# A change to a kernel

A Trainium2 kernel in raw Bass. Each change is traced through the code before it is run; then its result is given, and at the end why.

## The inputs

From the reference program:

~~~python
D_MODEL = 1024
BATCH = 1
SEQ = 256
DEPTH = 2
N_MIXERS = 2
N_A = (DEPTH + 1) // 2
N_B = DEPTH // 2
EPS = 1e-6
A_HEADS = 4
A_DQK = D_MODEL // 8
A_DV = D_MODEL // 4
A_CHUNK = 64
A_TOK = 2 * A_HEADS * A_DQK + 2 * A_HEADS * A_DV + 2 * A_HEADS
B_HEADS = 16
B_KV_HEADS = 2
B_GROUP = B_HEADS // B_KV_HEADS
B_HD = D_MODEL // 16
B_WINDOW = 128
B_BLOCK = 128
B_TOK = (B_HEADS + 2 * B_KV_HEADS) * B_HD
ROT_DIM = B_HD // 4
ROPE_THETA = 500000.0
N_MEM = 256
M_HEADS = 4
M_HD = D_MODEL // 8
M_Q = M_HEADS * M_HD
A_IN = A_TOK + M_Q
B_IN = B_TOK + M_Q
A_OUT = A_HEADS * A_DV + M_Q
B_OUT = B_HEADS * B_HD + M_Q
D_FF = 256 * ((8 * D_MODEL // 3 + 255) // 256)
DEPTH_2 = 1
CHUNK = 64
SSD_EXPAND = 2
SSD_INNER = SSD_EXPAND * D_MODEL
SSD_HEAD_DIM = 64
SSD_HEADS = SSD_INNER // SSD_HEAD_DIM
SSD_GROUPS = 4
SSD_HPG = SSD_HEADS // SSD_GROUPS
SSD_STATE = 128
SSD_CONV = 4
SSD_XBC = SSD_INNER + 2 * SSD_GROUPS * SSD_STATE
SCONV_DIM = D_MODEL
SCONV_K = 3
def setup_inputs(seed=0):
    out = dict(first_inputs(seed))
    for name, value in second_inputs(seed + 1).items():
        if name != "x":
            out[name + "_2"] = value
    return out
def setup_inputs(seed=0):
    import zlib
    import numpy as np
    out = dict(_drawn_inputs(seed))
    spreads = {}
    factors = {'mem_norm_g': 8.0,
     'ffn2_norm_g': 2.892,
     'xa_q_norm_g': 8.0,
     'xa_k_norm_g': 8.0,
     'a_h_norm_g': 3.782,
     'b_q_norm_g': 8.0,
     'b_k_norm_g': 8.0,
     'b_sinks': 200.0,
     'ssd_conv_b_2': 30.692,
     'norm_mix_w_2': 3.495,
     'd_skip_2': 57.0,
     'ssd_norm_w_2': 41.845,
     'norm_ffn_w_2': 5.353}
    for name, (base, spread) in spreads.items():
        noise = np.random.default_rng([zlib.crc32(name.encode()), seed]).standard_normal(out[name].shape)
        drawn = base * np.exp(spread * noise) if base else spread * noise
        out[name] = __import__('jax').numpy.asarray(drawn.astype(out[name].dtype))
    for name, factor in factors.items():
        out[name] = (out[name] * factor).astype(out[name].dtype)
    return out
~~~

## The kernel

This version passes the check below. Parts that the changes do not touch are left out, as marked.

~~~python
from contextlib import ExitStack
import concourse.bass as bass
import numpy as np
from concourse import mybir
F32 = mybir.dt.float32
F32R = mybir.dt.float32r
I32 = mybir.dt.int32
U16 = mybir.dt.uint16
ALU = mybir.AluOpType
ACT = mybir.ActivationFunctionType
AXX = mybir.AxisListType.X
P = 128
T = 256
D = 1024
DT = D // P
FF = 2816
NI = FF // 256
RING = 3
UNIT = 2048
EPS = 1e-6
NEG = -1e30
A_HD, M_HD, B_HD = 128, 128, 64
A_TOK, A_GATES = 3080, 3072
B_TOK = 1280
# ... lines 25 to 30 stand in the diff
    def __call__(self, step):
        self.n += 1
        assert step not in self.found, step
        self.found[step] = self.n
        return 1
    def at(self, step):
        return self.known[step] if self.known else 1
def plan_units():
    first, opens = {}, []
# ... lines 40 to 46 stand in the diff
    add("mixa_out", "d" * (A_OUT // 256))
    add("ffn1", ffn)
    add("ffn2", ffn)
    add("mixb", "d" * 7)
# ... lines 51 to 65 left out
def build(nc, a, out, known=None):
    U, OPENS = plan_units()
# ... lines 68 to 70 left out
    vec, act_, pe_, pool_, root_ = (counts[e] for e in ("vec", "act", "pe", "pool", "root"))
    with ExitStack() as ctx:
        def sb(name, shape, dt=F32):
            return ctx.enter_context(nc.sbuf_tensor(name, shape, dt))
        def sem(name):
            return ctx.enter_context(nc.semaphore(name))
        w_raw = sb("w_raw", [P, RING, UNIT])
        w_hi = sb("w_hi", [P, RING, UNIT], F32R)
        w_lo = sb("w_lo", [P, RING, UNIT], F32R)
# ... lines 80 to 89 stand in the diff
        ident = sb("ident", [P, P])
        ones = sb("ones", [P, P])
        cols = sb("cols", [P, 3, P])
        mask = sb("mask", [P, 384])
# ... lines 94 to 98 left out
        gain_qk = sb("gain_qk", [P, 2])
        rope = band[:, 384:416].rearrange("p (k t) -> p k t", k=2)
        turn_q, turn_k = (band[:, 416 + 64 * k:480 + 64 * k].rearrange("p (k t d) -> p k t d", k=2, t=2) for k in range(2))
        gain_bq, gain_bk = band[:, 544:608], band[:, 608:672]
# ... lines 103 to 113 stand in the diff
        pos = KB(39, 1).bitcast(I32)[:, 0:2]
        sq_out = tiles(KB(0, 8), D)
        gate_s, h_s = tiles(KB(8, 2)), tiles(KB(10, 2))
# ... lines 117 to 129 left out
        w_split = sem("w_split")
        w_used = sem("w_used")
# ... lines 132 to 137 left out
        a_stored, nm_landed = (sem(n) for n in ("a_stored", "nm_landed"))
        rows_stored = sem("rows_stored")
        rows_landed = [sem(f"rows_landed{k}") for k in range(2)]
        acc_ready = sem("acc_ready")
        turned = sem("turned")
        fin_loaded = sem("fin_loaded")
        x_new = sem("x_new")
        xh_ready, xl_ready = sem("xh_ready"), sem("xl_ready")
# ... lines 146 to 151 stand in the diff
            v = w.rearrange("(k p) c -> p k c", p=P)[:, :, bass.ds(c, 256)]
# ... lines 153 to 162 left out
        def gu_src(f, half, i):
            gate, up, at, _ = FFNS[f]
            rows_ = slice(512 * half, 512 * half + 512)
            return tuple(w[rows_, :].rearrange("(k p) c -> p k c", p=P)[:, :, bass.ds(i * 256 + o, 256)] for w, o in ((gate, 0), (up, at)))
        def down_src(f, i):
            return d_src(FFNS[f][3], i * 256)
# ... lines 169 to 197 left out
        PHASES = [("mem", "mem", None), ("ffn0", "ffn0", None), ("mixa", "mix0", 0.5), ("ffn1", "ffn1", 1.0),
# ... lines 199 to 203 left out
        norm_of = {p[0]: (n, p[1], p[2]) for n, p in enumerate(PHASES)}
# ... lines 205 to 207 left out
        def quarters(n):
            return QUARTERS if n < len(PHASES) - 1 else ((0, 0), (0, 1), (1, 0), (1, 1))
        def quarter(tt, half):
            return ps[:, 2 * half + tt, :]
        def turn_bank(n, k):
            name = PHASES[n][0]
            if n < 2:
                return k // 2
            if name.startswith("ffn"):
                return 6 + k // 2 % 2
            return (4 + (U[{"ssd": "dt"}.get(name, name)] + 2) % RING, STAT)[k // 2 % 2]
        def block_of(n, k):
            if n == 0:
                return ps[:, (0, 1, 2, 3, 6, STAT, 0, 1)[k], (k // 6) * T:(k // 6) * T + T]
            return ps[:, turn_bank(n, k), (k % 2) * T:(k % 2) * T + T]
        def normed_of(n):
            return (xg_hi, xg_lo) if n else (y_hi, y_lo)
        nth = {int(p[0][3:]): k for k, p in enumerate(q for q in PHASES if q[0].startswith("ffn"))}
        a_q, a_k = tiles(KB(0, 4)), tiles(KB(4, 4))
        a_nm, a_v = tiles(KB(8, 4)), tiles(KB(16, 8), D)
        a_e, a_s = tiles(KB(24, 6), 384), tiles(KB(30, 6), 384)
# ... lines 229 to 234 stand in the diff
        u_col = small[:, 0:8]
        GA = [4 + (U["mixa"] + k) % RING for k in range(3)]
        MA = min(GA[2], GA[0])
        PAIRS = ((GA[1], STAT), (GA[2], GA[0]))
        xq_a, xq_arows, xsq_arows = tiles(KB(44, 4)), tiles(KB(36, 4), 512), tiles(KB(40, 4), 512)
        p_a, pt_a = tiles(KB(0, 8)), tiles(KB(8, 8))
# ... lines 241 to 274 left out
        s_gate = {("ga", tt): KB(16 + 4 * tt, 4) for tt in range(2)}
        s_gate.update({("gb", tt): g.rearrange("p a b -> p (a b)") for tt, g in enumerate((s_in, s_cv))})
        s_br = tiles(KB(32, 4), 512)
        s_merged = tiles(KB(36, 8), D)
        r_half = sb("r_half", [P, 2])
        def gate_bank(g, tt):
            return (4 + (U["ga"] + tt) % RING) if g == 0 else (2, 4 + (U["ga"] + 2) % RING)[tt]
        A_BANK = ((0, 3), (1, 2))
        B_BANK = tuple(tuple(4 + (U["sproj"] - k) % RING if k else 7 for k in ks) for ks in ((3, 2), (1, 0)))
        ssd_small = sb("ssd_small", [P, 274])
        dt_bias, a_log = ssd_small[0:32, 0:1], ssd_small[0:32, 1:2]
        d_col, d_all = ssd_small[:, 2:18], ssd_small[:, 18:50]
        dt_col = ssd_small[:, 50:114]
        bias_col = ssd_small[:, 114:210]
        rise_col = ssd_small[:, 210:274].rearrange("p (b h) -> p h b", b=2)
        GB = [4 + (U["mixb"] + k) % RING for k in range(3)]
        Q_BANKS = ((GB[0], GB[1]), (GB[2], STAT))
        TURNS = [(kind, 4 * b + h) for kind, b in (("T", 0), ("S", 2), ("T", 1), ("S", 3), ("T", 2), ("T", 3)) for h in range(4)]
        BANK = {("S", h): (0, 1, 2, 3, GB[0], GB[1], 2, 3)[h] for h in range(8)}
        BANK.update({step: GB[i % 3] for i, step in enumerate(TURNS)})
        def query_r(b):
            return b_r[:, :, 4 * b:4 * b + 4]
        def half(b, h):
# ... lines 298 to 311 left out
        GATED_AT = {12: (0,), 14: (1,), 15: (2,), 17: (3,), 20: (4, 5), 21: (6, 7)}
        SQUARED_AT = {13: (0,), 15: (1,), 16: (2,), 18: (3,), 21: (4, 5), 22: (6, 7)}
        def conv_tile(c):
            return 16 + 2 * c if c < 4 else 2 * (c - 4)
        def bank(u):
            return 4 + u % RING
        def wide(ap, n=2):
            return ap.unsqueeze(1).broadcast_to([ap.shape[0], n, ap.shape[1]])
        A_rows = nc.dram_tensor("ssd_decay_rows", (32, T), F32).ap()
        a_spread = nc.dram_tensor("mixer_rows", (4, T), F32).ap()
        block = ctx.enter_context(nc.Block())
        def mem_quarter(eng, q):
            c = slice(256 * q, 256 * q + 256)
            eng.dma_start(memin[:, :, c], a["mem"][0].rearrange("(k p) d -> p k d", p=P)[:, :, c]).then_inc(mem_loaded[q], 16)
        def key_piece(eng, j):
            dst = w_raw[:, j // 4, 512 * (j % 4):512 * (j % 4) + 512]
            eng.dma_start(dst, a["mem_w_kv"][P * j:P * j + P, 0:512]).then_inc(piece_landed[j // 4, j % 4], 16)
        @block.sync
        def _(sp):
            def load(u, src, i=0, split_cols=False):
                if isinstance(i, int) and u + 6 * i >= NU:
                    return
                if u >= RING:
                    sp.wait_ge(w_split, u - RING + 1 + 6 * i)
                raw = w_raw[:, u % RING, :]
                width = UNIT // len(src)
                for j, part in enumerate(src):
                    if split_cols:
                        dst = raw.rearrange("p (k c) -> p k c", k=4)[:, :, 256 * j:256 * j + 256]
                    else:
                        dst = raw[:, width * j:width * j + width].rearrange("p (k c) -> p k c", k=part.shape[1])
                    sp.dma_start(dst, part).then_inc(piece_landed[u, j] if u < 2 else w_landed[u % RING], 16)
            def load_gates(u, w):
                sp.wait_ge(w_split, u - RING + 1)
                raw = w_raw[:, u % RING, :].rearrange("p (k c) -> p k c", c=256)
                v = w.rearrange("(k p) c -> p k c", p=P)
                sp.dma_start(raw[:, :, 0:32], v[:, :, A_GATES:A_GATES + 32]).then_inc(w_landed[u % RING], 16)
                sp.dma_start(raw[:, :, 32:256], v[:, :, A_GATES + 4:A_GATES + 228]).then_inc(w_landed[u % RING], 16)
# ... lines 350 to 356 stand in the diff
                gate_up(0, 0)
                gate_up(1, 0)
# ... lines 359 to 371 stand in the diff
                sp.wait_ge(pool_done, pool_.at("rows 0"))
                for at, ap, n, tile in vec_rows[2:]:
                    w = ap.shape[1]
                    for c in range(0, P, w):
                        sp.dma_start(rows[at:at + n, tile, c:c + w], ap).then_inc(loaded, 16)
                for j in range(2):
                    sp.dma_start(gate_bias[:, j:j + 1], a["a_gate_b"][0][4 * j:4 * j + 4].unsqueeze(1)).then_inc(loaded, 16)
# ... lines 379 to 396 left out
            def mixa():
# ... lines 398 to 413 left out
            def mixb():
# ... lines 415 to 422 left out
            def ssd():
# ... lines 424 to 472 left out
        def _(pool):
# ... lines 474 to 491 left out
            def mixb():
# ... lines 493 to 496 left out
            def mixa():
# ... lines 498 to 508 left out
            def ssd():
# ... lines 510 to 522 left out
            def ffn(f):
                base = (NI - 1) * nth[f]
                def cut(i):
                    for tt in range(2):
                        pool.wait_ge(ffn_h, 2 * (NI * nth[f] + i) + tt + 1)
                        pool.tensor_copy(h_words[:, :, tt::2], h_s[:, tt].bitcast(U16).rearrange("p (b c w) -> p w b c", w=2, c=P)).then_inc(ffn_cut, 1)
                def join(i):
# ... lines 530 to 541 stand in the diff
                elif name in ("mixa", "mixb", "ssd"):
                    {"mixa": mixa, "mixb": mixb, "ssd": ssd}[name]()
        @block.scalar
        def _(act):
            roots = [0]
            def round_(u, i=0):
                if isinstance(i, int) and u + 6 * i >= NU:
                    return
                act.wait_ge(w_landed[u % RING], 32 * (u // RING + (u % RING == 2)) + 64 * i)
                if u >= RING:
                    act.wait_ge(w_used, u - RING + 1 + 6 * i)
                act.activation(w_hi[:, u % RING, :], w_raw[:, u % RING, :], ACT.Copy).then_inc(w_rounded, 1)
# ... lines 554 to 601 left out
            def ffn(f, n, gain):
# ... lines 603 to 605 left out
                else:
# ... lines 607 to 614 left out
                    for j in range(2):
                        act.wait_ge(pe_done, pe_.at("M kT"))
                        act.activation(mem_k[:, 2 * j:2 * j + 2], tiles(ps[:, j, :]), ACT.Copy).then_inc(act_done, act_(f"M kT {j}"))
                if f:
# ... lines 619 to 654 stand in the diff
                def columns(k):
                    act.wait_ge(pe_done, pe_.at(f"M turn {k // 2}"))
                    act.activation(y_hi[:, k], block_of(n, k), ACT.Identity, scale=col(gain, k)).then_inc(xh_ready, 1)
                for j, ks in enumerate(KEY_ORDER):
# ... lines 659 to 666 left out
                for tt in range(2):
                    act.wait_ge(rs_vec, root_.at(f"norm {n}") + 3)
                    act.wait_ge(w_used, u + 2)
                    act.activation(key_rows[:, 512 * tt:512 * tt + 512], ps[:, 4 + tt, :], ACT.Identity,
                                   scale=mem_r[:, tt:tt + 1]).then_inc(act_done, act_(f"M k {tt}"))
# ... lines 672 to 694 left out
            def mixa(n, gain):
# ... lines 696 to 1022 left out
        def _(dve):
            roots = [0]
            def split(u, i=0):
                if isinstance(i, int) and u + 6 * i >= NU:
                    return
                s = u % RING
                dve.wait_ge(w_rounded, u + 1 + 6 * i)
                dve.tensor_tensor(w_lo[:, s, :], w_raw[:, s, :], w_hi[:, s, :].bitcast(F32),
                                  ALU.subtract).then_inc(w_split, 1)
# ... lines 1032 to 1107 left out
            def evac(dst, u, i=0, scale=1.0, r=None, at=None):
                dve.wait_ge(w_used, u + 1 + 6 * i)
                dve.scalar_tensor_tensor(out=dst, in0=tiles(ps[:, bank(u) if at is None else at, :]), scalar=scale, in1=wide(rstd[:, :] if r is None else r),
                                         op0=ALU.mult, op1=ALU.mult).then_inc(drained[u % RING], 1)
            def ffn(f, n, gain, factor):
                u = U[f"ffn{f}"]
                if f:
                    norm(n, gain, factor, u)
# ... lines 1116 to 1163 stand in the diff
                    dve.wait_ge(xh_ready, k + 1)
                    dve.scalar_tensor_tensor(out=y_lo[:, k], in0=block_of(n, k), scalar=col(gain, k), in1=y_hi[:, k].bitcast(F32),
                                             op0=ALU.mult, op1=ALU.subtract).then_inc(xl_ready, 1)
                for j, ks in enumerate(KEY_ORDER):
# ... lines 1168 to 1199 left out
            def rope_angles():
# ... lines 1201 to 1206 left out
                for j, shift in ((1, 0.0), (0, 0.25)):
# ... lines 1208 to 1217 left out
                    src = ang
# ... lines 1219 to 1413 left out
                        dve.tensor_tensor(b_s[:, h % 8], ps[:, BANK["S", h], 0:384], window[:, :], ALU.add).then_inc(vec_done, vec(f"B s {h}"))
# ... lines 1415 to 1635 left out
                            dve.scalar_tensor_tensor(out=s_merged[:, tt, 512 * g:512 * g + 512], in0=s_gate["ga", tt][:, 512 * g:512 * g + 512], scalar=1.0,
                                                     in1=ps[:, A_BANK[g][tt], :], op0=ALU.add, op1=ALU.mult).then_inc(vec_done, vec(f"S am {g} {tt}"))
# ... lines 1638 to 1770 left out
        def _(pe):
            def block_passes(dst, wsl, w_at, xh, xl, start, stop, inc=None):
                s = wsl
                hi, lo = w_hi[:, s, w_at:w_at + P], w_lo[:, s, w_at:w_at + P]
# ... lines 1775 to 1778 left out
            def row_passes(dst, xh, xl, s, at, start, stop, width=512, tile=None):
                hi, lo = w_hi[:, s, at:at + width], w_lo[:, s, at:at + width]
                if tile is not None:
                    pe.wait_ge(xh_ready, tile + 1)
                pe.matmul(dst, xh, hi, start=start, stop=False, skip_group_check=True)
                pe.matmul(dst, xh, lo, start=False, stop=False, skip_group_check=True)
                if tile is not None:
                    pe.wait_ge(xl_ready, tile + 1)
                return pe.matmul(dst, xl, hi, start=False, stop=stop, skip_group_check=True)
            def g_unit(u, i=0, X=None, kt0=0, offs=(0, P), into=None, norm=None, opens=True, ready=None):
                s, b = u % RING, 4 + (u if into is None else into) % RING
                xh, xl = X or (xg_hi, xg_lo)
                pe.wait_ge(w_split, u + 1 + 6 * i)
                if opens and fills[u] > 1:
                    pe.wait_ge(drained[s], fills[u] - 1 + 2 * i)
                order = [(n, off, k) for n, off in enumerate(offs) for k in range(8)]
                if norm is not None:
# ... lines 1796 to 1810 left out
            def norm_pair(u, norm):
# ... lines 1812 to 1823 left out
                for h in range(2):
                    ks = range(4 * h, 4 * h + 4)
# ... lines 1826 to 1863 left out
            def gate_up(u, half_, it=0, norm=None, first=None):
                s = u % RING
                pe.wait_ge(w_split, u + 1 + 6 * it)
                for tt in range(2):
                    if first is not None:
                        pe.wait_ge(ffn_h, first + tt)
                    for k in range(4):
                        kt = 4 * half_ + k
                        tok = slice(tt * P, tt * P + P)
                        last = row_passes(ps[:, 4 + tt, :], xg_hi[:, kt, tok], xg_lo[:, kt, tok], s, 512 * k, kt == 0, kt == 7,
                                          tile=8 * norm + kt if norm is not None and tt == 0 else None)
                    if half_ and tt == 0:
                        last.then_inc(ffn_gu, 1)
                    if norm is not None and norm > 1 and half_ == 0 and tt == 0:
                        turn(norm, 2)
                        turn(norm, 3)
                last.then_inc(w_used, 1)
# ... lines 1881 to 1890 left out
            def d_unit(u, it=0, Y=None, y0=0, start=False, norm=None, hidden=None):
                s = u % RING
                yh, yl = Y or (y_hi, y_lo)
                pe.wait_ge(w_split, u + 1 + 6 * it)
                for j, (tt, h) in enumerate(quarters(norm or 0)):
                    tok = slice(tt * P, tt * P + P)
                    if j == 3 and norm == len(PHASES) - 1:
                        pe.wait_ge(vec_done, vec.at("F partial"))
                        for c, dst in ((0, quarter(tt, h)[:, 0:256]), (256, ps[:, STAT, 0:256])):
                            for k in range(2):
                                last = row_passes(dst, yh[:, y0 + k, tok], yl[:, y0 + k, tok], s, k * D + 512 * h + c,
                                                  c == 256 and k == 0, k == 1, width=256)
                            if c == 0:
                                last.then_inc(acc_ready, 1)
                        continue
                    for k in range(2):
                        last = row_passes(quarter(tt, h), yh[:, y0 + k, tok], yl[:, y0 + k, tok], s, k * D + 512 * h,
                                          start and k == 0, k == 1)
                    if norm is not None and j < 3:
                        last.then_inc(acc_ready, 1)
                    if norm is not None and norm < len(PHASES) - 1 and j in (1, 2):
                        turn(norm, j - 1)
                    if hidden and j == 1:
                        hidden()
                last.then_inc(w_used, 1)
# ... lines 1916 to 1928 left out
            def ffn(f, n):
# ... lines 1930 to 1942 left out
                def hidden(i):
                    pe.wait_ge(ffn_h, 2 * (NI * nth[f] + i) + 2)
                    for fb in range(2):
# ... lines 1946 to 1974 stand in the diff
                    if j:
                        row_unit(u + 3, (6, 7), (y_hi, y_lo), 4, False, True)
                    else:
                        for k in range(4):
                            if k < 2:
                                pe.wait_ge(vec_done, vec.at(f"split half {u + 2}"))
# ... lines 1981 to 2385 left out
    half = B_HD // 8
# ... lines 2387 to 2401 left out
~~~

## The check

Each version is built for the chip and then run in the instruction-level simulator with its race detector on. The run must end, and the outputs must be finite and agree with the reference within bounds. A version can fail by a data race, a semaphore race, a deadlock, NaN or inf, wrong values, a read of memory that it has not written, or a refusal by the build. The simulator fills memory that was never written with NaN and refuses most reads of bytes that still belong to an earlier tile. The race detector takes semaphore waits and drains, with what follows from them, as order. Queue order serves between TensorE's matmuls and transposes, except in the row-tile case below; on another engine it does not order a compute instruction's write after an earlier compute instruction's read, whatever the distance. It also counts as data races, when nothing orders them, two engines on one PSUM bank and 32-partition quadrant, reads included; two matmuls from different row tiles of one tiling mode into one bank and quadrant; and two Pool instructions in which different Q7 cores both read or both write the same 16 partitions, the cores being counted from each operand's start partition. A wait on an engine's compute instruction covers its earlier compute instructions. Most reads of SBUF or PSUM bytes last written under another tensor's name are refused, padding included.

## Change 1, to the kernel above

~~~diff
--- before.py
+++ after.py
@@ -25,6 +25,13 @@
 A_OUT = 1536
 SSD_XBC, SSD_DT, SSD_SB, SSD_SC, SSD_SX, SSD_GA, SSD_GB = 2048, 5120, 5152, 6176, 7200, 8224, 9248
 SETS = {"lnexp": "natural_log_exp_and_others", "silu": "silu_and_others", "exp": "exp_and_others"}
+PAIR = 7
+def gate_at(i, half):
+    if i < PAIR + 2:
+        return half if i == 0 else 3 * PAIR + 1 if i == PAIR + 1 else 3 * i - 1 + half
+    return 3 * i - (3 if i == PAIR + 2 else 2) + half
+def down_at(i):
+    return 3 * i + (4 if i < PAIR - 1 else 5 if i < PAIR + 1 else 3)
 class Count:
     def __init__(self, known):
         self.n, self.known, self.found = 0, known, {}
@@ -40,7 +47,7 @@
     def add(name, pattern):
         first[name] = len(opens)
         opens.extend(c == "g" for c in pattern)
-    ffn = "d" * (3 * NI)
+    ffn = "d" * (3 * NI - 1)
     add("mem", "dddd")
     add("ffn0", ffn)
     add("mixa", "ggggg" + "d" * 10)
@@ -80,10 +87,11 @@
         x = sb("x", [P, 2, D])
         xg_hi = sb("xg_hi", [P, DT, T], F32R)
         xg_lo = sb("xg_lo", [P, DT, T], F32R)
+        y_at = nc.sbuf_base
         y_hi = sb("y_hi", [P, 16, T], F32R)
         y_lo = sb("y_lo", [P, 16, T], F32R)
-        rstd = sb("rstd", [P, T])
-        r2 = sb("r2", [P, T])
+        row_r = sb("row_r", [P, 2, T])
+        rstd, r2 = row_r[:, 0], row_r[:, 1]
         norms = sb("norms", [P, 12])
         mem_r = sb("mem_r", [P, 2])
         ssq, rn_v, rn_y, rn_t, rcol = norms[:, 0:4], norms[:, 4:6], norms[:, 6:8], norms[:, 8:10], norms[:, 10:12]
@@ -103,11 +111,16 @@
         small = sb("small", [P, 64])
         mem_k = sb("mem_k", [P, 4, T])
         mem_v = sb("mem_v", [P, 2, 512])
+        scr_at = nc.sbuf_base
         scr = sb("scr", [P, 14336])
+        y_raw = nc.alloc_sbuf_tensor_at("y_raw", [P, 32, T], F32, offset=y_at)
+        scr_r = nc.alloc_sbuf_tensor_at("scr_r", [P, 14336], F32R, offset=scr_at)
         ps = ctx.enter_context(nc.psum_tensor("ps", [P, 8, 512], F32))
         STAT = 7
         def KB(at, size):
             return scr[:, int(at * 256):int((at + size) * 256)]
+        def KBR(at, size):
+            return scr_r[:, int(at * 256):int((at + size) * 256)]
         def tiles(ap, n=T):
             return ap.rearrange("p (k t) -> p k t", t=n)
         rows, early = tiles(KB(12, 1.5), P), KB(13.5, 0.5)[0:24]
@@ -146,6 +159,7 @@
         squared, stat_done = sem("squared"), sem("stat_done")
         rs_vec, rs_act = sem("rs_vec"), sem("rs_act")
         ffn_gu, ffn_silu, ffn_h, ffn_ht, ffn_hh, ffn_hl = (sem(n) for n in ("ffn_gu", "ffn_silu", "ffn_h", "ffn_ht", "ffn_hh", "ffn_hl"))
+        t_landed = [sem(f"t_landed{k}") for k in range(4)]
         ffn_cut, ffn_back, ffn_joined = (sem(n) for n in ("ffn_cut", "ffn_back", "ffn_joined"))
         vec_done, act_done, pe_done, pool_done = (sem(n) for n in ("vec_done", "act_done", "pe_done", "pool_done"))
         def g_src(w, c):
@@ -229,6 +243,16 @@
         a_o = tiles(KB(36, 8), D)
         a_den = KB(24, 1)
         a_rows = tiles(KB(48, 8))
+        flat = "p k t -> p (k t)"
+        t_lo = [y_hi[:, 4:12].rearrange(flat), y_lo[:, 4:12].rearrange(flat), KBR(0, 8), KBR(24, 8)]
+        t_raw = [y_raw[:, 4:12].rearrange(flat), y_raw[:, 20:28].rearrange(flat), KB(0, 8), KB(24, 8)]
+        t_hi = [KBR(at, 8) for at in (32, 32, 40, 40)]
+        T1, T3, T2, T4 = range(4)
+        x_sum = tiles(KB(40, 8))
+        s_raw, s_lo = tiles(KB(48, 8), 512), tiles(KBR(48, 8), 512)
+        s_hi = [y[:, at:at + 2].rearrange(flat) for y in (y_hi, y_lo) for at in (12, 14)]
+        snap = [KB(22, 2), KB(12, 2), KB(14, 2), row_r.rearrange("p k t -> p (k t)")]
+        M1, U2, U3, M5 = range(4)
         GI, GF, GL, LOGF, CUM, GU, GM, GE = range(8)
         a_h = tiles(KB(24, 8), D)
         a_squares = tiles(KB(44, 8))
@@ -350,7 +374,13 @@
             def ffn(f):
                 u = U[f"ffn{f}"]
                 def gate_up(half, i):
-                    load(u + (3 * i - 1 if i else 0) + half, gu_src(f, half, i), split_cols=True)
+                    load(u + gate_at(i, half), gu_src(f, half, i), split_cols=True)
+                def down(i):
+                    load(u + down_at(i), down_src(f, i))
+                def block(k, half):
+                    j, part = half, gu_src(f, *((0, PAIR), (0, PAIR + 1), (1, PAIR + 1), (1, PAIR))[k])[half]
+                    dst = t_raw[k].rearrange("p (k c) -> p k c", k=4)[:, :, 256 * j:256 * j + 256]
+                    sp.dma_start(dst, part).then_inc(t_landed[k], 16)
                 def turn_back(i):
                     sp.wait_ge(ffn_cut, 2 * ((NI - 1) * nth[f] + i) + 2)
                     sp.dma_start_transpose(out=h_back, in_=h_sent).then_inc(ffn_back, 16)
@@ -359,13 +389,34 @@
                 gate_up(0, 1)
                 if f == 0:
                     small_inputs()
-                for i in range(1, NI):
+                for i in range(1, PAIR):
                     gate_up(1, i)
-                    load(u + 3 * i + 1, down_src(f, i - 1))
+                    down(i - 1)
+                    if i < 5:
+                        block(i - 1, 0)
+                    gate_up(0, i + 1)
+                    turn_back(i - 1)
+                    if i < 5:
+                        block(i - 1, 1)
+                gate_up(1, PAIR)
+                gate_up(1, PAIR + 1)
+                down(PAIR - 1)
+                turn_back(PAIR - 1)
+                gate_up(0, PAIR + 2)
+                gate_up(1, PAIR + 2)
+                down(PAIR)
+                down(PAIR + 1)
+                turn_back(PAIR)
+                if PAIR + 3 < NI:
+                    gate_up(0, PAIR + 3)
+                turn_back(PAIR + 1)
+                for i in range(PAIR + 3, NI):
+                    gate_up(1, i)
+                    down(i - 1)
                     if i < NI - 1:
                         gate_up(0, i + 1)
                     turn_back(i - 1)
-                load(u + 3 * NI - 1, down_src(f, NI - 1))
+                down(NI - 1)
                 if f == 4:
                     sp.dma_start(fin_gain, a["final_norm_w_2"].partition_broadcast(P)).then_inc(fin_loaded, 16)
             def small_inputs():
@@ -530,12 +581,31 @@
                     pool.wait_ge(ffn_back, 16 * (base + i + 1))
                     pool.tensor_copy(KB(20, 2).bitcast(U16).rearrange("p (b t w) -> p w b t", w=2, t=P),
                                      h_back.rearrange("p (w b) t -> p w b t", w=2)).then_inc(ffn_joined, 1)
+                def x_sums():
+                    pool.wait_ge(xl_ready, 8 * (norm_of[f"ffn{f}"][0] + 1))
+                    for k in range(0, 8, 2):
+                        pool.tensor_tensor(x_sum[:, k:k + 2], xg_hi[:, k:k + 2].bitcast(F32), xg_lo[:, k:k + 2].bitcast(F32),
+                                           ALU.add).then_inc(pool_done, pool_(f"X {f} {k}"))
+                def s_sums():
+                    a11, a12, a21, a22 = (x_sum[:, 4 * h:4 * h + 4, P * tt:P * tt + P] for tt in range(2) for h in range(2))
+                    s1, s2, s3, s4 = (tiles(s_raw[:, j], P) for j in range(4))
+                    pool.wait_ge(pool_done, pool_.at(f"X {f} 6"))
+                    pool.tensor_tensor(s1, a21, a22, ALU.add).then_inc(pool_done, pool_(f"S1 {f}"))
+                    pool.tensor_tensor(s3, a11, a21, ALU.subtract).then_inc(pool_done, pool_(f"S3 {f}"))
+                    pool.wait_ge(pool_done, pool_.at(f"S1 {f}"))
+                    pool.tensor_tensor(s2, s1, a11, ALU.subtract).then_inc(pool_done, pool_(f"S2 {f}"))
+                    pool.wait_ge(pool_done, pool_.at(f"S2 {f}"))
+                    pool.tensor_tensor(s4, a12, s2, ALU.subtract).then_inc(pool_done, pool_(f"S4 {f}"))
                 cut(0)
                 join(0)
                 for i in range(1, NI - 1):
                     cut(i)
                     pool.wait_ge(ffn_hl, NI * nth[f] + i)
                     join(i)
+                    if i == 1:
+                        x_sums()
+                    if i == 2:
+                        s_sums()
             for name, _, _ in PHASES[:-1]:
                 if name.startswith("ffn"):
                     ffn(int(name[3:]))
@@ -619,36 +689,92 @@
                     root(rn_y, rn_v)
                     act.preload_act_table_set(SETS["silu"])
                 act.wait_ge(rs_vec, root_.at(f"norm {n}") + 3)
-                def silu(g, i, tt, it=0):
-                    if tt == 0:
-                        act.wait_ge(ffn_gu, NI * nth[f] + i + 1)
-                    else:
-                        act.wait_ge(w_used, g + 2 + 6 * it)
-                    act.activation(gate_s[:, tt], ps[:, 4 + tt, 0:256], ACT.Silu, scale=rcol[:, tt:tt + 1]).then_inc(ffn_silu, 1)
+                def silu(i, tt, src=None):
+                    if src is None:
+                        if tt == 0:
+                            act.wait_ge(ffn_gu, (NI - 2) * nth[f] + (i + 1 if i < PAIR else i - 1))
+                        else:
+                            act.wait_ge(w_used, u + gate_at(i, 1) + 1)
+                    if i and i + NI * nth[f]:
+                        act.wait_ge(ffn_h, 2 * (NI * nth[f] + i - 1) + tt + 1)
+                    act.activation(gate_s[:, tt], ps[:, 4 + tt, 0:256] if src is None else src[:, 0:256], ACT.Silu, scale=rcol[:, tt:tt + 1]).then_inc(ffn_silu, 1)
                 def hidden_high(i, p):
                     act.wait_ge(ffn_joined, (NI - 1) * nth[f] + i + 1)
                     act.activation(y_hi[:, 2 * p:2 * p + 2], h_t, ACT.Copy).then_inc(ffn_hh, 1)
-                def step(g, i, p, it=0, last=False):
-                    round_(g + 2, it)
-                    hidden_high(i - 1, 1 - p)
-                    round_(g + 3, it)
+                def step(i, last=False):
+                    v = u + gate_at(i, 0)
+                    round_(v + 2)
+                    hidden_high(i - 1, (i - 1) % 2)
+                    if i == 4:
+                        t_high(T1, f"T1 {f}")
+                    if i == 5:
+                        s_high()
+                    round_(v + 3)
                     for tt in range(2):
-                        silu(g, i, tt, it)
-                    round_(g + 4, it)
+                        silu(i, tt)
+                    if i == 5:
+                        t_high(T2, f"T2 {f}")
+                    round_(v + 4)
                     if last:
                         act.wait_ge(ffn_ht, nth[f] + 1)
-                        act.activation(y_hi[:, 2 * p:2 * p + 2], tiles(ps[:, 6, :]), ACT.Copy).then_inc(ffn_hh, 1)
-                silu(u, 0, 0)
+                        act.activation(y_hi[:, 2 * (i % 2):2 * (i % 2) + 2], tiles(ps[:, 6, :]), ACT.Copy).then_inc(ffn_hh, 1)
+                def t_high(k, made):
+                    act.wait_ge(vec_done, vec.at(made))
+                    if k == T2:
+                        act.wait_ge(pool_done, pool_.at(f"S4 {f}"))
+                    act.activation(t_hi[k], t_raw[k], ACT.Copy).then_inc(act_done, act_(f"T hi {f} {k}"))
+                def s_high():
+                    act.wait_ge(pool_done, pool_.at(f"S4 {f}"))
+                    for j in range(4):
+                        act.activation(s_hi[j], s_raw[:, j], ACT.Copy).then_inc(act_done, act_(f"S hi {f} {j}"))
+                def taken(k, bank_):
+                    act.activation(snap[k], ps[:, bank_, :], ACT.Copy).then_inc(act_done, act_(f"snap {f} {k}"))
+                def pair():
+                    n = u + gate_at(PAIR, 0)
+                    round_(n + 2)
+                    act.wait_ge(w_used, n + 1)
+                    taken(M1, 6)
+                    act.wait_ge(pe_done, pe_.at(f"M5 {f}"))
+                    t_high(T3, f"T3 {f}")
+                    taken(M5, 7)
+                    act.wait_ge(pe_done, pe_.at(f"M6 {f}"))
+                    taken(U2, 6)
+                    t_high(T4, f"T4 {f}")
+                    hidden_high(PAIR - 1, (PAIR - 1) % 2)
+                    round_(n + 3)
+                    round_(n + 4)
+                    act.wait_ge(vec_done, vec.at(f"C11 {f}"))
+                    silu(PAIR, 0, snap[M1])
+                    round_(n + 5)
+                    act.wait_ge(pe_done, pe_.at(f"M7 {f}"))
+                    taken(U3, 6)
+                    act.wait_ge(vec_done, vec.at(f"C21 {f}"))
+                    silu(PAIR, 1, snap[U3])
+                    silu(PAIR + 1, 0, snap[U2])
+                    silu(PAIR + 1, 1, snap[M5])
+                    i = PAIR + 2
+                    round_(n + 6)
+                    hidden_high(i - 2, i % 2)
+                    round_(n + 7)
+                    for tt in range(2):
+                        silu(i, tt)
+                    hidden_high(i - 1, (i - 1) % 2)
+                    round_(n + 8)
+                    round_(n + 9)
+                silu(0, 0)
                 round_(u + 3)
-                silu(u, 0, 1)
-                step(u + 2, 1, 1)
-                step(u + 5, 2, 0)
+                silu(0, 1)
+                step(1)
+                step(2)
                 if f == 1:
                     act.wait_ge(vec_done, vec.at("sine 0"))
                     for j in range(2):
                         act.activation(rope[:, j], rope[:, j], ACT.Sin).then_inc(act_done, act_(f"rope {j}"))
-                for i in range(3, NI):
-                    step(u + 3 * i - 1, i, i % 2, last=i == NI - 1)
+                for i in range(3, PAIR):
+                    step(i)
+                pair()
+                for i in range(PAIR + 3, NI):
+                    step(i, last=i == NI - 1)
             def mem(n, gain):
                 u = U["mem"]
                 act.wait_ge(vec_done, vec.at("mem gain"))
@@ -1116,48 +1242,112 @@
                 token_root(n)
                 if f == 0:
                     split(u + 2)
-                def product(i):
-                    for tt in range(2):
-                        dve.wait_ge(ffn_silu, 2 * (NI * nth[f] + i) + tt + 1)
-                        dve.scalar_tensor_tensor(out=h_s[:, tt], in0=ps[:, 4 + tt, 256:512], scalar=rcol[:, tt:tt + 1], in1=gate_s[:, tt],
-                                                 op0=ALU.mult, op1=ALU.mult).then_inc(ffn_h, 1)
+                def product(i, tt, src=None):
+                    dve.wait_ge(ffn_silu, 2 * (NI * nth[f] + i) + tt + 1)
+                    if i > PAIR:
+                        dve.wait_ge(ffn_cut, 2 * ((NI - 1) * nth[f] + i - 1) + tt + 1)
+                    dve.scalar_tensor_tensor(out=h_s[:, tt], in0=ps[:, 4 + tt, 256:512] if src is None else src[:, 256:512], scalar=rcol[:, tt:tt + 1],
+                                             in1=gate_s[:, tt], op0=ALU.mult, op1=ALU.mult).then_inc(ffn_h, 1)
                 def hidden_low(i, p, h=None):
                     dve.wait_ge(ffn_hh, NI * nth[f] + i + 1)
                     dve.tensor_tensor(y_lo[:, 2 * p:2 * p + 2], h_t if h is None else h, y_hi[:, 2 * p:2 * p + 2].bitcast(F32),
                                       ALU.subtract).then_inc(ffn_hl, 1)
                 extra = rope_angles() if f == 1 else iter(())
-                def step(g, i, p, it=0, more=False, last=False):
-                    split(g + 2, it)
+                def step(i, more=False, last=False):
+                    v, p = u + gate_at(i, 0), i % 2
+                    split(v + 2)
                     hidden_low(i - 1, 1 - p)
                     if more:
                         next(extra, None)
-                    split(g + 3, it)
-                    product(i)
+                    if i == 3:
+                        t_sum(T1, T3, T1, "T1")
+                    if i == 4:
+                        t_sum(T3, T2, T3, "T3")
+                    if i == 5:
+                        t_sum(T4, T4, T2, "T4")
+                    if i == 6:
+                        t_low(T2)
+                    split(v + 3)
+                    for tt in range(2):
+                        product(i, tt)
                     if more:
                         next(extra, None)
                     if last:
                         hidden_low(i, p, tiles(ps[:, 6, :]))
-                    split(g + 4, it)
+                    if i == 4:
+                        t_sum(T2, T2, T1, "T2")
+                    if i == 5:
+                        t_low(T1)
+                    if i == 6:
+                        s_low_()
+                    split(v + 4)
                     if more:
                         next(extra, None)
-                product(0)
+                def t_sum(out, first, second, name):
+                    for k in (first, second):
+                        dve.wait_ge(t_landed[k], 32 * (nth[f] + 1))
+                    if name != "T1":
+                        dve.wait_ge(vec_done, vec.at({"T3": f"T1 {f}", "T2": f"T3 {f}", "T4": f"T2 {f}"}[name]))
+                    dve.tensor_tensor(t_raw[out], t_raw[first], t_raw[second],
+                                      ALU.subtract).then_inc(vec_done, vec(f"{name} {f}"))
+                def t_low(k):
+                    dve.wait_ge(act_done, act_.at(f"T hi {f} {k}"))
+                    dve.tensor_tensor(t_lo[k], t_raw[k], t_hi[k].bitcast(F32), ALU.subtract).then_inc(vec_done, vec(f"T lo {f} {k}"))
+                def s_low_():
+                    for j in range(4):
+                        dve.wait_ge(act_done, act_.at(f"S hi {f} {j}"))
+                        dve.tensor_tensor(s_lo[:, j], s_raw[:, j], s_hi[j].bitcast(F32), ALU.subtract).then_inc(vec_done, vec(f"S lo {f} {j}"))
+                def pair():
+                    n = u + gate_at(PAIR, 0)
+                    split(n + 2)
+                    t_low(T3)
+                    t_low(T4)
+                    dve.wait_ge(w_used, n + 2)
+                    dve.wait_ge(act_done, act_.at(f"snap {f} {M1}"))
+                    dve.tensor_tensor(snap[M1], ps[:, 4, :], snap[M1], ALU.add).then_inc(vec_done, vec(f"C11 {f}"))
+                    hidden_low(PAIR - 1, (PAIR - 1) % 2)
+                    split(n + 3)
+                    product(PAIR, 0, snap[M1])
+                    dve.wait_ge(w_used, n + 3)
+                    dve.wait_ge(act_done, act_.at(f"snap {f} {U2}"))
+                    dve.tensor_tensor(snap[U2], ps[:, 7, :], snap[U2], ALU.add).then_inc(vec_done, vec(f"C12 {f}"))
+                    split(n + 4)
+                    dve.wait_ge(act_done, act_.at(f"snap {f} {U3}"))
+                    dve.tensor_tensor(snap[M5], snap[U3], snap[M5], ALU.add).then_inc(vec_done, vec(f"C22 {f}"))
+                    dve.wait_ge(pe_done, pe_.at(f"M4 {f}"))
+                    dve.wait_ge(vec_done, vec.at(f"C22 {f}"))
+                    dve.tensor_tensor(snap[U3], ps[:, 5, :], snap[U3], ALU.add).then_inc(vec_done, vec(f"C21 {f}"))
+                    product(PAIR, 1, snap[U3])
+                    product(PAIR + 1, 0, snap[U2])
+                    product(PAIR + 1, 1, snap[M5])
+                    split(n + 5)
+                    i = PAIR + 2
+                    split(n + 6)
+                    hidden_low(i - 2, i % 2)
+                    split(n + 7)
+                    for tt in range(2):
+                        product(i, tt)
+                    hidden_low(i - 1, (i - 1) % 2)
+                    split(n + 8)
+                    split(n + 9)
+                product(0, 0)
+                product(0, 1)
                 split(u + 3)
-                step(u + 2, 1, 1, more=f == 1)
+                step(1, more=f == 1)
                 if f == 0:
                     dve.wait_ge(pe_done, pe_.at("vectors"))
                     dve.tensor_copy(cols[:, 0, N_EARLY:], ps[:, STAT, N_EARLY:P]).then_inc(vec_done, vec("cols 0"))
                     dve.tensor_copy(cols[:, 1:, :], ps[:, STAT, P:3 * P].rearrange("p (a b) -> p a b", a=2)).then_inc(vec_done, vec("cols"))
                     dve.wait_ge(vec_done, vec.at("cols"))
                     gains()
-                step(u + 5, 2, 0, more=True)
+                step(2, more=True)
                 for _ in extra:
                     pass
-                bodies = (NI - 3) // 2
-                with dve.Fori(0, bodies - 1) as b:
-                    step(u + 8, 2 * b + 3, 1, b)
-                    step(u + 11, 2 * b + 4, 0, b)
-                step(u + 8 + 6 * (bodies - 1), NI - 2, 1)
-                step(u + 11 + 6 * (bodies - 1), NI - 1, 0, last=True)
+                for i in range(3, PAIR):
+                    step(i)
+                pair()
+                for i in range(PAIR + 3, NI):
+                    step(i, last=i == NI - 1)
             def mem(n, gain, factor):
                 u = U["mem"]
                 def columns(k):
@@ -1946,29 +2136,60 @@
                         for tt in range(2):
                             last = pe.transpose(ps[:, 6, fb * T + tt * P:fb * T + tt * P + P], h_s[:, tt, fb * P:fb * P + P], ident[:, :])
                     last.then_inc(ffn_ht, 1)
-                def down(v, i, p, it=0, **kw):
+                def down(i, **kw):
                     pe.wait_ge(ffn_hl, NI * nth[f] + i + 1)
-                    d_unit(v, it, y0=2 * p, **kw)
+                    d_unit(u + down_at(i), y0=2 * (i % 2), **kw)
                 def taken(i):
                     return 2 * (NI * nth[f] + i) + 1
-                for i in (1, 2):
-                    gate_up(u + 3 * i - 1, 0, first=taken(i - 1))
-                    gate_up(u + 3 * i, 1)
+                def block(bank_, xh, xl, hi, lo, start):
+                    for k in range(4):
+                        c = slice(512 * k, 512 * k + 512)
+                        pe.matmul(ps[:, bank_, :], xh[:, k], hi[:, c], start=start and k == 0, stop=False, skip_group_check=True)
+                        pe.matmul(ps[:, bank_, :], xh[:, k], lo[:, c], start=False, stop=False, skip_group_check=True)
+                        last = pe.matmul(ps[:, bank_, :], xl[:, k], hi[:, c], start=False, stop=k == 3, skip_group_check=True)
+                    return last
+                def weights(v):
+                    pe.wait_ge(w_split, v + 1)
+                    return w_hi[:, v % RING], w_lo[:, v % RING]
+                def x_block(tt, half_):
+                    return tuple(x_[:, 4 * half_:4 * half_ + 4, P * tt:P * tt + P] for x_ in (xg_hi, xg_lo))
+                def t_block(k):
+                    pe.wait_ge(vec_done, vec.at(f"T lo {f} {k}"))
+                    return t_hi[k], t_lo[k]
+                def s_block(j):
+                    pe.wait_ge(vec_done, vec.at(f"S lo {f} {j}"))
+                    return tiles(s_hi[j], P), tiles(s_lo[:, j], P)
+                def pair():
+                    n = u + gate_at(PAIR, 0)
+                    block(6, *x_block(0, 0), *weights(n), True).then_inc(w_used, 1)
+                    block(7, *s_block(0), *t_block(T1), True).then_inc(pe_done, pe_(f"M5 {f}"))
+                    pe.wait_ge(act_done, act_.at(f"snap {f} {M1}"))
+                    block(6, *s_block(1), *t_block(T2), False).then_inc(pe_done, pe_(f"M6 {f}"))
+                    pe.wait_ge(ffn_h, taken(PAIR - 1) + 1)
+                    block(4, *x_block(0, 1), *weights(n + 1), True).then_inc(w_used, 1)
+                    pe.wait_ge(act_done, act_.at(f"snap {f} {M5}"))
+                    block(7, *s_block(3), *weights(n + 2), False).then_inc(w_used, 1)
+                    pe.wait_ge(act_done, act_.at(f"snap {f} {U2}"))
+                    block(6, *s_block(2), *t_block(T3), False).then_inc(pe_done, pe_(f"M7 {f}"))
+                    block(5, *x_block(1, 1), *t_block(T4), True).then_inc(pe_done, pe_(f"M4 {f}"))
+                    down(PAIR - 1)
+                    pe.wait_ge(vec_done, vec.at(f"C21 {f}"))
+                    gates(PAIR + 2)
+                    down(PAIR)
+                    down(PAIR + 1)
+                def gates(i, first=None):
+                    gate_up(u + gate_at(i, 0), 0, first=first)
+                    gate_up(u + gate_at(i, 1), 1)
+                for i in range(1, PAIR):
+                    gates(i, taken(i - 1))
                     if f == 0 and i == 1:
                         pe.wait_ge(act_done, act_.at("M kT 1"))
-                    down(u + 3 * i + 1, i - 1, (i - 1) % 2, start=i == 1)
-                bodies = (NI - 3) // 2
-                with pe.Fori(0, bodies - 1) as b:
-                    for j in range(2):
-                        gate_up(u + 8 + 3 * j, 0, b, first=taken(2 * b + 2 + j))
-                        gate_up(u + 9 + 3 * j, 1, b)
-                        down(u + 10 + 3 * j, 2 * b + 2 + j, j, b)
-                v = u + 6 * (bodies - 1)
-                for j in range(2):
-                    gate_up(v + 8 + 3 * j, 0, first=taken(NI - 3 + j))
-                    gate_up(v + 9 + 3 * j, 1)
-                    down(v + 10 + 3 * j, NI - 3 + j, j, hidden=(lambda: hidden(NI - 1)) if j else None)
-                down(u + 3 * NI - 1, NI - 1, 0, norm=n + 1)
+                    down(i - 1, start=i == 1)
+                pair()
+                for i in range(PAIR + 3, NI):
+                    gates(i, taken(i - 1))
+                    down(i - 1, hidden=(lambda: hidden(NI - 1)) if i == NI - 1 else None)
+                down(NI - 1, norm=n + 1)
             def mem(n):
                 u = U["mem"]
                 def value_unit(j):
~~~

### Trace

1. Hunks in order.
 - Constants: `PAIR = 7`, `gate_at`, `down_at`, giving unit offsets inside a feed-forward phase.
 - `plan_units`: `ffn = "d" * (3 * NI - 1)`, one unit fewer per phase.
 - Allocation: `row_r` replaces `rstd` and `r2`. `y_raw` and `scr_r` are laid over `y_hi`/`y_lo` and `scr`. `KBR` is added.
 - Semaphores `t_landed[0..3]`.
 - Views `t_lo`, `t_raw`, `t_hi`, `x_sum`, `s_raw`, `s_lo`, `s_hi`, `snap`.
 - SP: loads go by `gate_at`/`down_at`; `block` fetches four weight blocks.
 - Pool: `x_sums`, `s_sums`.
 - Act: `silu(i, tt, src)`, `t_high`, `s_high`, `taken`, `pair`.
 - DVE: `product(i, tt, src)`, `t_sum`, `t_low`, `s_low_`, `pair`; the loop is unrolled.
 - PE: `block`, `pair`, `gates`, `down(i)`; banks 4 to 7.

2. Unit numbering, by hand. FF = 2816, so NI = 11 and a phase owns offsets 0..31.
 - `gate_at`: i=0 gives 0,1. i=1 gives 2,3. i=6 gives 17,18. i=7 gives 20,21. i=8 gives 22. i=9 gives `3*9 - 3` = 24,25. i=10 gives `3*10 - 2` = 28,29.
 - `down_at`: i=0 gives 4, i=5 gives 19, i=6 gives 18+5 = 23, i=7 gives 26, i=8 gives 24+3 = 27, i=9 gives 30, i=10 gives 30+3 = 33.
 - The offsets 0..30 are covered once each. Offset 31 is covered by nothing, and 33 lies outside the phase. The old code gave the last down projection its own number, `u + 3 * NI - 1` (32 of 33 units); the new formula has no such case.

3. Does any line correct the last number? SP ends with `down(NI - 1)`, which is `load(u + down_at(i), down_src(f, i))`, so it loads u+33. PE ends with `down(NI - 1, norm=n + 1)`, which is `d_unit(u + down_at(i), ...)`, also u+33. Act and DVE go by `v = u + gate_at(10, 0)` = u+28 and handle v+2, v+3, v+4 = u+30, u+31, u+32. Act and DVE therefore expect a unit u+31 that SP never loads.

4. Real values in the first phase. `add("mem", "dddd")` puts ffn0 at u = 4, and the next phase starts at 36.
 - SP: `load(37)` waits `w_split >= 35`, which split(34) provides (unit 34 is `down(9)`). Its bytes go to slot 37 % 3 = 1.
 - Act, `step(10, last=True)`: round_(34), then `hidden_high(9, 1)`, then round_(35). That waits `w_landed[2] >= 32 * (35 // 3 + 1)` = 384.
 - Slot 2 holds units 2, 5, ..., 32: eleven units of 32, which is 352. The twelfth would be unit 35. `t_landed` is a separate set, so the block DMAs do not add to it.
 - The next unit for slot 2 is 38, whose load waits `w_split >= 36`, which means split(35). DVE's split(35) waits `w_rounded >= 36`, which is act's round_(35).
 The cycle is act on SP's load 38, SP on DVE, DVE on act. Act never reaches `silu(10, ...)`, DVE stops at split(35), and PE stops in the gate units of i=10 or later; d_unit(37) would need `w_split >= 38`. The hang is in ffn0 and does not depend on timing.

5. Could SP cause something else first? Its mixa lines are left out. If they load 36 and 37 by `load`, 36 waits for 34 and 37 waits for 35, both already met. A second pair of DMAs then goes into slot 1 on top of the d10 load with no wait between. The Trainium skill's DMA page says that two DMAs on the same queue are not ordered in their writes, so this would be an unordered write pair just before the stall. It depends on unseen lines, while the cycle of step 4 does not.

6. Is the first block DMA safe in ffn0? `block(0, 0)` follows `down(0)` = load(8), which waits `w_split >= 6`, so unit 5 is split. round_(5) needed `w_used >= 3`, so units 0..2 are used. The DMA writes `y_raw[:, 4:12]`, which are tiles 4, 6, 8, 10 of `y_hi`. In mem, `row_unit(u + 3, (6, 7), (y_hi, y_lo), 4, False, True)` apparently reads tiles from 4 up with unit 3, and that unit is covered only by `w_used >= 4`. DVE's position at split(5) relative to a wait on unit 3 is left out, so this stays open. The same question applies after mixa, whose sixth out unit would read tiles 6 and 7.

7. Pair, PE side, with n = u+20. M1 goes to bank 6 from unit n, M5 to bank 7, and M6 adds into bank 6 after `snap M1`. Bank 4 waits `taken(PAIR - 1) + 1`, so product 6 has read both banks 4 and 5. M3 adds into bank 7 after `snap M5`, M7 into bank 6 after `snap U2`, and M4 opens bank 5. `w_used` rises in order n, n+1, n+2, then down(6) = n+3. Gates of i=9 wait for `C21`, which comes after C11 and C12 on DVE, so banks 4, 5 and 7 have been read. Closed.

8. In-place aliases. `t_low` reads `t_raw[k]` and writes `t_lo[k]` on the same bytes elementwise, under the name PE then reads. T1 and T3 share `KBR(32, 8)`: `t_high(T3)` comes after `M5`, which read T1. T2 and T4 share `KBR(40, 8)`: T4 comes after `M6`. `x_sum` lies under T2's high part, and `t_high` waits for `S4`. Closed.

9. Landing counts. Each `t_landed[k]` gets two DMAs of 16 per phase, matching `32 * (nth[f] + 1)`. `ffn_gu` gets 9 per phase (i = 0..6, 9, 10), matching `(NI - 2) * nth[f]` with i-1 after the pair. Closed.

10. Space: `row_r` has the same bytes as its predecessors, the two aliases add none, and the shapes flatten to 2048 or 512. No refusal is visible.

11. Weighing. The certain fault is the last down unit numbered 33 instead of 31, so act's round_(35) waits for 384 against 352. It is met on every schedule at the end of ffn0. The possible faults are the block DMA over mem's normalised tiles and the doubled slot-1 load; both hang on unseen lines and would be reported as data races. The forecast is a hang, with a data race as the alternative.

Verdict before the run: it deadlocks (chance of passing: 3 in 100).

### Result

The version failed with a data race.

~~~text
RaceCondition: Single-core race (core 0)
WRITE(y_raw_49) without proper synchronization with prior op READ(y_hi) which is PE instruction #122, but this WRITE is only synchronized with PE instructions through #120. The current op is SDMA packets on HWDGE queue of SP (qSPDynamicHW) engines 0,1,2,3,4,5,6,7,8,9,10,11,12,13,14,15 (#47 on engine 0).
Prior Instruction I-6383 :  PE Matmult out=[dt.float32@ps_set+3072:[[4096, 128], [1, 512]]] in=[dt.float32r@w_lo_set:[[6144, 128], [1, 512]], dt.float32r@y_hi_set+1024:[[4096, 128], [1, 128]]] start_tensor_calc=False stop_tensor_calc=False tile_size=(128, 128) tile_position=(0, 0) 
Current Instruction I-108 :  SP DMACopy out=[dt.float32@y_raw_49_set+1024:[[8192, 128], [512, 4], [1, 256]]] in=[dt.float32@in_ffn1_w_in_dram_set+1792:[[5632, 128], [720896, 4], [1, 256]]] queue=qSPDynamicHW mode=Copy oob_is_err=True cce_op=AluOpType.bypass single_packet=False ant_dge_precooked=True  update:S[t_landed0]+=16
~~~

## Trying a fix

Step 6 left this fault open. The later write is `block(0, 0)`, SP's copy to `y_raw` +1024 with `t_landed0`. The earlier read is PE #122 of tile 4 of `y_hi`, while SP is ordered only through #120. The repair makes each block wait for `w_used` at `u`. Step 4's number 33 becomes 31.

~~~diff
--- before.py
+++ after.py
@@ -32,5 +32,5 @@
     return 3 * i - (3 if i == PAIR + 2 else 2) + half
 def down_at(i):
-    return 3 * i + (4 if i < PAIR - 1 else 5 if i < PAIR + 1 else 3)
+    return 3 * i + (4 if i < PAIR - 1 else 5 if i < PAIR + 1 else 3 if i < NI - 1 else 1)
 class Count:
     def __init__(self, known):
@@ -381,4 +381,5 @@
                     j, part = half, gu_src(f, *((0, PAIR), (0, PAIR + 1), (1, PAIR + 1), (1, PAIR))[k])[half]
                     dst = t_raw[k].rearrange("p (k c) -> p k c", k=4)[:, :, 256 * j:256 * j + 256]
+                    sp.wait_ge(w_used, u)
                     sp.dma_start(dst, part).then_inc(t_landed[k], 16)
                 def turn_back(i):
~~~

`w_used` at `u` counts every unit before the phase, so the last readers of tiles 4 to 11 are done, in ffn0 and in later phases. Those units need nothing that SP issues after the wait, so no cycle appears. With 31 the offsets 0 to 31 are each loaded once, in order. No space is added. The risk is scratch under `KB(0, 8)`, `KB(24, 8)` or `x_sum` that left-out lines, such as the rope angles, still use. Chance of passing: 66 in 100.

The patched version failed with a data race.

~~~text
PsumBankConflict: PSUM bank conflict (core 0): PE WRITE(ps) and the earlier Activation READ(ps) both use PSUM bank 5, partitions 0-31, and nothing orders them: the earlier instruction is Activation instruction #189 and engine PE is only synchronized with Activation instructions through #186. Two engines may not access one 2048-byte PSUM bank within the same 32-partition quadrant at the same time, reads included and whether or not their bytes overlap (here partitions 0-127 on Activation and 0-127 on PE): the bank is one single-ported RAM per partition and the hardware does not arbitrate. On trn2 the NEFF runs to completion and NRT reports TRAINIUM_NC_ERROR_TYPE_PSUM_COLLISION (NRT_EXEC_COMPLETED_WITH_ERR, code 1004), a colliding read can return corrupted data and a colliding Activation or DVE write is mostly dropped; measured for every pairing of a PE write, an Activation read or write and a DVE read or write in one block, clean across quadrants and across banks. Order the two with a semaphore wait, or put them on different banks. (neuron-cc's scheduler fences such pairs, in a pass co
~~~

### A second try, on top of the first

The first fault is gone; one it hid now shows. The message, cut at its end, says that PE writes bank 5 while Activation #189 reads it, PE being ordered only through #186. Likely place: mixa. With 32 units per `ffn`, `U["mixa"]` fell from 37 to 36, so `GA` went from 5, 6, 4 to 4, 5, 6. `MA = min(GA[2], GA[0])` is still 4. If left-out lines use `MA` and its neighbour, 4 and 5 were `GA[2]` and `GA[0]`; now 5 is `GA[1]`, a bank of the other pair. The line at fault is `ffn = "d" * (3 * NI - 1)`. A repair has to restore phase starts modulo `RING`, also for `ssd`. Returning to `3 * NI` does so for every left-out line. The added unit carries B22 again, and M3 takes its last two steps from it.

~~~diff
--- before.py
+++ after.py
@@ -30,7 +30,7 @@
     if i < PAIR + 2:
         return half if i == 0 else 3 * PAIR + 1 if i == PAIR + 1 else 3 * i - 1 + half
-    return 3 * i - (3 if i == PAIR + 2 else 2) + half
+    return 3 * i - (2 if i == PAIR + 2 else 1) + half
 def down_at(i):
-    return 3 * i + (4 if i < PAIR - 1 else 5 if i < PAIR + 1 else 3 if i < NI - 1 else 1)
+    return 3 * i + (4 if i < PAIR - 1 else 6 if i < PAIR + 1 else 4 if i < NI - 1 else 2)
 class Count:
     def __init__(self, known):
@@ -48,5 +48,5 @@
         first[name] = len(opens)
         opens.extend(c == "g" for c in pattern)
-    ffn = "d" * (3 * NI - 1)
+    ffn = "d" * (3 * NI)
     add("mem", "dddd")
     add("ffn0", ffn)
@@ -402,4 +402,5 @@
                 gate_up(1, PAIR)
                 gate_up(1, PAIR + 1)
+                load(u + gate_at(PAIR, 0) + 3, gu_src(f, 1, PAIR + 1), split_cols=True)
                 down(PAIR - 1)
                 turn_back(PAIR - 1)
@@ -763,4 +764,5 @@
                     round_(n + 8)
                     round_(n + 9)
+                    round_(n + 10)
                 silu(0, 0)
                 round_(u + 3)
@@ -1310,5 +1312,5 @@
                     split(n + 3)
                     product(PAIR, 0, snap[M1])
-                    dve.wait_ge(w_used, n + 3)
+                    dve.wait_ge(w_used, n + 4)
                     dve.wait_ge(act_done, act_.at(f"snap {f} {U2}"))
                     dve.tensor_tensor(snap[U2], ps[:, 7, :], snap[U2], ALU.add).then_inc(vec_done, vec(f"C12 {f}"))
@@ -1332,4 +1334,5 @@
                     split(n + 8)
                     split(n + 9)
+                    split(n + 10)
                 product(0, 0)
                 product(0, 1)
@@ -2143,6 +2146,6 @@
                 def taken(i):
                     return 2 * (NI * nth[f] + i) + 1
-                def block(bank_, xh, xl, hi, lo, start):
-                    for k in range(4):
+                def block(bank_, xh, xl, hi, lo, start, ks=range(4)):
+                    for k in ks:
                         c = slice(512 * k, 512 * k + 512)
                         pe.matmul(ps[:, bank_, :], xh[:, k], hi[:, c], start=start and k == 0, stop=False, skip_group_check=True)
@@ -2170,5 +2173,6 @@
                     block(4, *x_block(0, 1), *weights(n + 1), True).then_inc(w_used, 1)
                     pe.wait_ge(act_done, act_.at(f"snap {f} {M5}"))
-                    block(7, *s_block(3), *weights(n + 2), False).then_inc(w_used, 1)
+                    block(7, *s_block(3), *weights(n + 2), False, range(2)).then_inc(w_used, 1)
+                    block(7, *s_block(3), *weights(n + 3), False, range(2, 4)).then_inc(w_used, 1)
                     pe.wait_ge(act_done, act_.at(f"snap {f} {U2}"))
                     block(6, *s_block(2), *t_block(T3), False).then_inc(pe_done, pe_(f"M7 {f}"))
~~~

All phase starts return to the passing kernel's numbers, so mixa and ssd get their old banks. Offsets 0 to 32 are each loaded, rounded, split and used once: 22 and 23 serve M3, 24 is `down(6)`, 32 is `down(10)`. C12 waits for both halves through `n + 4`. The ring waits, walked by hand through the pair, close no cycle. The risk is scratch shared with left-out lines in later phases, and the bank cause is inferred. Chance of passing: 66 in 100.

The patched version passed the check.

The pass shows that the three repairs hold together; none was tested alone, and the patched version was not run on a chip. In ffn0 the wait cures the race with no more order than unit 3 needs; in a feed-forward phase that follows another it also waits for a down unit that reads none of tiles 4 to 11. The bank cause guesses at left-out lines. Returning to `3 * NI` gives up the saved unit and loads B22 again; the seven products stay. If the guess holds, restoring the phase starts is not the only repair: `MA`, with its readers, could be mended instead.

## Why change 1 failed

The deciding rule is that a wait covers a buffer's readers only if its count reaches the last unit that reads the bytes. The block's chain, `load(8)` to `split(5)` to `round_(5)`, ends at `w_used >= 3`: units 0 to 2, where unit 3 is needed. The detector's rule is that only waits and drains, and what follows from them, order a DMA after a matmul. Before the change the printed weight loads went to `w_raw` alone, so none could meet mem's readers. A chip is exposed too: the Trainium skill's architecture page calls unsynchronised access to the same memory a real hazard, and weights could replace normalised memory before the matmul reads it. That was not run.

The second rule: banks follow unit numbers modulo `RING`, so a phase shorter by one moves the banks of later phases. With 33 units the residues were kept. The PSUM message itself names the error 1004 on trn2.

The trace in hindsight. Step 6 had the tiles and the guard `w_used >= 3`, but ended with "this stays open", and step 11 forecast the hang instead. The block is issued at i = 1 of ffn0 and the hang sits at i = 10, so the race is reported first whatever the DMA's timing.

The hang of steps 3 and 4 is supported by the printed lines: `round_(35)` wants 32 × 12 = 384 against 11 × 32 = 352. No run showed it: the race came first, and the first try mended the number together with it.

Step 1 noted one unit fewer per phase, but the trace did not carry this into the banks of later phases. Step 7 looks at the banks inside the pair only. The second run then stopped at a bank conflict; its place in mixa is likely, not shown.

The numbers of step 9 recount correctly.

To carry over. When a prefetch lands in a buffer that an earlier phase used, follow its wait back to a consumer count and compare that with the last unit that reads those bytes. Rank an unordered pair by where its later access is issued, ahead of a hang further on. When a phase changes length, recount what later phases derive from their start modulo the ring.
